# A change to a kernel

A Trainium2 kernel in raw Bass. Each change is traced through the code before it is run; then its result is given, and at the end why.

## The inputs

From the reference program:

~~~python
D_MODEL = 1024
BATCH = 1
SEQ = 1024
DEPTH = 2
DEC_BATCH = 1
DEC_SEQ = 64
PAST_LEN = 256
CHUNK = 64
Q_BLOCK = 128
N_EVEN = (DEPTH + 1) // 2
N_ODD = DEPTH // 2
HEAD_DIM = 64
H_A = 4
DK_A = HEAD_DIM
DV_A = 2 * HEAD_DIM
H_B = 8
DK_B = HEAD_DIM
H_C = D_MODEL // HEAD_DIM
C_PAST_CHUNKS = 8
C_BAND_PAST = C_PAST_CHUNKS * CHUNK
REL_CLIP = 256
D_FF = 4 * D_MODEL
NORM_EPS = 1e-6
A_QK = H_A * 2 * DK_A
A_V = H_A * DV_A
B_QK = H_B * DK_B
D_IN_EVEN = 2 * A_QK + A_V + 3 * B_QK + H_B
D_MIX = A_V + B_QK
NEG_INF = -1e30
kernel_name = 'hybrid_streaming_encoder_step'
_drawn_inputs = setup_inputs
def setup_inputs(seed: int = 0) -> dict:
    key = jax.random.key(seed)
    ks = jax.random.split(key, 32)
    def nrm(k, shape, scale=1.0):
        return scale * jax.random.normal(k, shape, jnp.float32)
    w_c = min(C_BAND_PAST, PAST_LEN)
    return {
        'x_prompt': nrm(ks[0], (BATCH, SEQ, D_MODEL)),
        'x_sample': nrm(ks[1], (DEC_BATCH, DEC_SEQ, D_MODEL)),
        'cache_a_k': nrm(ks[2], (N_EVEN, DEC_BATCH, PAST_LEN, H_A, 2 * DK_A)),
        'cache_a_v': nrm(ks[3], (N_EVEN, DEC_BATCH, PAST_LEN, H_A, DV_A)),
        'cache_b_k': nrm(ks[4], (N_EVEN, DEC_BATCH, PAST_LEN, H_B, DK_B)),
        'cache_b_v': nrm(ks[5], (N_EVEN, DEC_BATCH, PAST_LEN, H_B, DK_B)),
        'cache_b_logf': jax.nn.log_sigmoid(2.0 + nrm(ks[6], (N_EVEN, DEC_BATCH, PAST_LEN, H_B), 0.5)),
        'cache_c_k': nrm(ks[7], (N_ODD, DEC_BATCH, w_c, H_C, HEAD_DIM)),
        'cache_c_v': nrm(ks[8], (N_ODD, DEC_BATCH, w_c, H_C, HEAD_DIM)),
        'w_in_even': nrm(ks[9], (N_EVEN, D_MODEL, D_IN_EVEN), D_MODEL ** -0.5),
        'b_forget': 2.0 + nrm(ks[10], (N_EVEN, H_B), 0.1),
        'lam_q1': nrm(ks[11], (N_EVEN, DK_A), 0.1),
        'lam_k1': nrm(ks[12], (N_EVEN, DK_A), 0.1),
        'lam_q2': nrm(ks[13], (N_EVEN, DK_A), 0.1),
        'lam_k2': nrm(ks[14], (N_EVEN, DK_A), 0.1),
        'subln_g': 1.0 + nrm(ks[15], (N_EVEN, DV_A), 0.05),
        'w_out_even': nrm(ks[16], (N_EVEN, D_MIX, D_MODEL), D_MIX ** -0.5),
        'w_in_odd': nrm(ks[17], (N_ODD, D_MODEL, 3 * D_MODEL), D_MODEL ** -0.5),
        'rel_bias': nrm(ks[18], (N_ODD, H_C, 2 * REL_CLIP + 1), 0.5),
        'w_out_odd': nrm(ks[19], (N_ODD, D_MODEL, D_MODEL), D_MODEL ** -0.5),
        'g_pre_mix': 1.0 + nrm(ks[20], (DEPTH, D_MODEL), 0.05),
        'g_post_mix': 1.0 + nrm(ks[21], (DEPTH, D_MODEL), 0.05),
        'g_pre_ffn': 1.0 + nrm(ks[22], (DEPTH, D_MODEL), 0.05),
        'g_post_ffn': 1.0 + nrm(ks[23], (DEPTH, D_MODEL), 0.05),
        'w_ffn_up': nrm(ks[24], (DEPTH, D_MODEL, D_FF), D_MODEL ** -0.5),
        'w_ffn_down': nrm(ks[25], (DEPTH, D_FF, D_MODEL), D_FF ** -0.5),
    }
def setup_inputs(seed=0):
    import zlib
    import numpy as np
    out = dict(_drawn_inputs(seed))
    spreads = {}
    factors = {}
    for name, (base, spread) in spreads.items():
        noise = np.random.default_rng([zlib.crc32(name.encode()), seed]).standard_normal(out[name].shape)
        drawn = base * np.exp(spread * noise) if base else spread * noise
        out[name] = __import__('jax').numpy.asarray(drawn.astype(out[name].dtype))
    for name, factor in factors.items():
        out[name] = (out[name] * factor).astype(out[name].dtype)
    return out
~~~

## The kernel

This version passes the check below. Parts that the changes do not touch are left out, as marked.

~~~python
import concourse.bass as bass
from concourse import mybir
from contextlib import ExitStack, contextmanager
P = 128
D_MODEL, D_FF = 1024, 4096
KT_D = D_MODEL // P
N_PROMPT, N_SAMPLE, N_CACHE = 1024, 64, 256
TOK = N_PROMPT + N_SAMPLE
CHUNKS = [(0, 384), (384, 384), (768, 320)]
GROUPS = 8
FF_GROUPS = 8
KCOLS = N_PROMPT + N_CACHE + N_SAMPLE
# ... lines 13 to 23 stand in the diff
PRODUCTS["last"] = ([(t, 3 * o + m) for o in range(7) for t in range(3) for m in range(3)] + [(t, m) for t in range(3) for m in range(3 * KT_D - 3, 3 * KT_D)]
                    + [(t, m) for t in range(3, 8) for m in range(3 * KT_D)])
def slot_products(kind, s):
    p0, p1 = SLOT_END[kind][s - 1] if s else 0, SLOT_END[kind][s]
    if (kind, s) == ("last", 1):
        return p0, p1, p1
    return p0, p0 + (min(VALUES_AT, p1) if s == 0 else (p1 - p0) * 11 // 20), p1
def steps_in(kind, s):
    p0, _, p1 = slot_products(kind, s)
# ... lines 33 to 37 left out
def block_of(kind, b):
    if b == SAMPLE:
        n = N_CACHE + N_SAMPLE
        return N_PROMPT, N_PROMPT, n, {"A": 1024 - 3 * P, "B": N_PROMPT, "C": C_BAND - 3 * P}[kind]
    n = P * (b + 1) if kind != "C" else min(C_BAND, P * (b + 1))
    k0 = P * (b + 1) - n
    return P * b, k0, n, {"A": 1024 - n, "B": k0, "C": C_BAND - n}[kind]
def banks_of(n):
    return -(-n // 512)
def key_tiles(kind, b):
    _, k0, n, _ = block_of(kind, b)
    first = SAMPLE if b == SAMPLE else k0 // P
    return [(o, min(P, n - o), first + o // P) for o in range(0, n, P)]
class Section:
    def __init__(self, kind, layer, reps, per, units=0, att="", g0=0, proj=False, f=0, last=False, nxt=0):
        self.kind, self.layer, self.reps, self.per = kind, layer, reps, per
        self.units = units
# ... lines 55 to 61 stand in the diff
    def blocks(self, s):
# ... lines 63 to 68 stand in the diff
    def end(self, name):
        return self.base.get(name, 0) + self.per.get(name, 0) * self.reps
    def pick(self, i, first, per):
        return first if self.reps == 1 else i * per + first
STAGE = [0, 1, 2, 0]
def stage_loads(units):
    return {f"ld{s}": 16 * sum(STAGE[u] == s for u in units) for s in range(3)}
# ... lines 76 to 81 left out
FROM_ONE = ("S", "ttr", "T", "tA", "tD", "pv", "oe", "oa", "ot", "ost")
def make_sections():
# ... lines 84 to 100 left out
    for layer in (0, 1):
# ... lines 102 to 113 left out
        for f, reps in ((0, 1), (1, FF_GROUPS - 2), (FF_GROUPS - 1, 1)):
            last = f == FF_GROUPS - 1
# ... lines 116 to 127 left out
def section(kind, layer, last=False):
# ... lines 129 to 163 left out
    at = [(t, c, what) for what, ticks in plan[engine].items() for c, t in enumerate(ticks)]
# ... lines 165 to 167 left out
    return sum(SQUARES[k] for k in range(1, n)) + t
# ... lines 169 to 175 left out
def build_program(nc, x_in, w_in, gains_in, subg_in, bf_in, lam_in, kcache, vcache, logf_cache, alibi, rel_bias,
# ... lines 177 to 180 left out
    with ctx:
        spot = [-(-nc.sbuf_base // 32) * 32]
        def place(name, offset, shape, dt=f32, size=4):
# ... lines 184 to 187 left out
        def own(name, shape, dt=f32, size=4):
            t, spot[0] = place(name, spot[0], shape, dt, size)
            return t
        XH, XL = own("XH", [P, 8 * TOK], f32r), own("XL", [P, 8 * TOK], f32r)
        WH = [own(f"WH{s}", [P, 8 * P], f32r) for s in range(4)]
        WL = [own(f"WL{s}", [P, 8 * P], f32r) for s in range(4)]
        WS = [own(f"WS{s}", [P, 8 * P]) for s in range(3)]
        ident, ones = own("ident", [P, P]), own("ones", [P, P])
# ... lines 196 to 206 stand in the diff
        r, xb = spot[0], 8 * TOK * 4
        assert r % 64 == 0
        XRES, _ = place("XRES", r, [P, 8 * TOK])
        U, _ = place("U", r, [P, 8 * TOK], f32r)
        ACC, z = place("ACC", r + xb, [P, 8 * TOK])
        QT, z1 = place("QT", z, [P, TOK])
        KT, z1 = place("KT", z1, [P, KCOLS])
        VT, z1 = place("VT", z1, [P, TOK])
        TU, z2 = place("TU", z, [P, 2, 384])
        TS, _ = place("TS", z2, [P, 2, 384])
        SQ, z1 = place("SQ", z1, [P, 2, 384])
        OC0, _ = place("OC0", z, [P, KT_D * CHUNKS[0][1]])
        PSO = RB
        PSX, z1 = place("PSX", z1, [P, 384])
        DG, z1 = place("DG", z1, [P, 2, 384])
        Qh, a = place("Qh", r, [P, QCOLS], f32r)
# ... lines 223 to 225 left out
        V, a = place("V", a, [P, 11, P])
        BIAS, a = place("BIAS", a, [P, 2, KCOLS])
        f0 = a
        PR, a = place("PR", a, [P, 2, 2, N_PROMPT])
        PT, a = place("PT", a, [P, 2, 8, P])
# ... lines 231 to 233 left out
        ZF, _ = place("ZF", f0, [8, KCOLS])
        FA, _ = place("FA", f0 + KCOLS * 4, [8, KCOLS])
# ... lines 236 to 241 left out
        NC, _ = place("NC", f0 - KCOLS * 4, [8, KCOLS])
        RB0, _ = place("RB0", z + (TOK + KCOLS + 384) * 4, [16, 513])
        RB1, _ = place("RB1", z + (2 * TOK + KCOLS) * 4, [16, 768])
        x_scr = [nc.dram_tensor(f"x_scr{n}", (P, 8 * TOK), f32).ap() for n in range(3)]
# ... lines 246 to 249 left out
        ps = ctx.enter_context(nc.psum_tensor("ps", [P, 8, 512], f32))
# ... lines 251 to 260 left out
        sem = {n: semaphore(n) for n in names}
# ... lines 262 to 282 left out
        def norms_over(eng, first_attention):
            n = 0 if first_attention.layer == 0 else 2
            for name, each in (("hl", 2), ("ps", 1), ("rbc", 1)):
                wait(eng, name, each * (nth_of(n, 2, "pre") + 1))
            for c in range(3):
# ... lines 288 to 296 stand in the diff
            if full < len(tiles):
                out.append((PT[0:N_SAMPLE, m, t + full, :], both(m)[0:N_SAMPLE, (t + full) * P:(t + full + 1) * P]))
            return out
        def queries(kind, b):
            q0 = block_of(kind, b)[0]
            return slice(q0, q0 + (N_SAMPLE if b == SAMPLE else P))
# ... lines 303 to 305 left out
        def _(sp):
# ... lines 307 to 322 left out
            for dst, src in ((ident, ident_in), (below, below_in), (above, above_in), (subg, subg_in), (bF, bf_in)):
                sp.dma_start(dst[:, :], src).then_inc(sem["const"], 16)
# ... lines 325 to 331 left out
            for sec in SECTIONS:
# ... lines 333 to 338 left out
                        sp.wait_ge(sem["ps"], 3)
# ... lines 340 to 344 left out
                elif sec.kind == "ATT":
# ... lines 346 to 363 left out
                    def values(sec, i):
                        wait(sp, "pv", sec.at(i, "pv"))
                        sp.dma_start(V[:, 8:10, :], vcache[sec.g0 + i, :, :, :]).then_inc(sem["vc"], 16)
                    for i in range(sec.reps):
# ... lines 368 to 383 left out
                        wait(sp, "evD", sec.at(i, "evD"))
# ... lines 385 to 387 left out
                        if sec.proj:
                            for u in range(3):
                                load_unit(sec, i, u, u, 3)
                            sp.wait_ge(sem["qkhi"], sec.at(i, "qkhi", 2))
# ... lines 392 to 429 left out
        def _(pool):
# ... lines 431 to 434 left out
            def norm(n, c, what):
                o, w = CHUNKS[c]
                cols = slice(8 * o, 8 * (o + w))
                if what == "post_load" and n in (2, 4):
                    pool.wait_ge(sem["D"], section("FF", n // 2 - 1, True).at(None, "D", 12 + (8 * (c + 1) if n == 2 else 0)))
                    pool.wait_ge(sem[f"xst{c}"], 16 * (n - 1))
                    dst = ct(XRES, c, 0, 8) if n == 2 else ct(XH, c, 0, 8).bitcast(f32)
                    pool.dma_start(dst, x_scr[n - 2][:, cols]).then_inc(sem[f"xl{c}"], 16)
                elif what in ("post_pow", "pre_pow"):
# ... lines 444 to 446 left out
                    pool.tensor_tensor(RS[:, :], ST[:, :], halfpow[:, :], ALU.pow).then_inc(sem["pw"], 1)
# ... lines 448 to 461 left out
                    pool.tensor_copy(PSO[:, o:o + w], SQ[:, t % 2, 0:w]).then_inc(sem["sum"], 1)
                else:
                    pool.wait_ge(sem["sum"], squares_at(n, t))
                    pool.tensor_tensor(PSO[:, o:o + w], PSO[:, o:o + w], SQ[:, t % 2, 0:w], ALU.add).then_inc(sem["sum"], 1)
# ... lines 466 to 470 left out
            pool.wait_ge(sem["ps"], 3)
            pool.memset(ZZ[:, :], 0.0).then_inc(sem["zz"], 1)
            for sec in SECTIONS:
# ... lines 474 to 516 left out
                elif sec.kind == "OUT":
                    n = 1 + 2 * sec.layer
                    for c, (t0, w) in enumerate(CHUNKS):
                        if c == 0:
                            pool.wait_ge(sem["S"], sec.at(None, "S"))
# ... lines 522 to 525 left out
                        src = x_in if n == 1 else x_scr[1]
                        pool.dma_start(ct(XRES, c, 0, 8), src[:, 8 * t0:8 * (t0 + w)]).then_inc(sem[f"xl{c}"], 16)
# ... lines 528 to 551 left out
        def _(act):
            def hi_unit(sec, i, k, u, uses, release):
# ... lines 554 to 556 left out
                act.copy(WH[u][:, :], WS[st][:, :]).then_inc(sem["whi"], 1)
            def norm(n, c, what):
                w = CHUNKS[c][1]
                h = int(what[-1]) if what[-1].isdigit() else 0
                if what == "pre_rb":
                    j = JOBS.index((n, c, "pre"))
                    act.wait_ge(sem["rb"], j + 1)
                    act.copy(RB[:, CHUNKS[c][0]:CHUNKS[c][0] + w], ps[:, 6 + j % 2, 0:w]).then_inc(sem["rbc"], 1)
# ... lines 565 to 588 left out
            def square(n, t, src):
                wait(act, "sum", squares_at(n, t - 1))
# ... lines 591 to 602 left out
            act.copy(WH[0][:, 0:4 * P], WS[0][:, 0:4 * P]).then_inc(sem["wha"], 1)
# ... lines 604 to 607 left out
            act.copy(WH[0][:, 4 * P:], WS[0][:, 4 * P:]).then_inc(sem["whi"], 1)
# ... lines 609 to 630 left out
            for sec in SECTIONS:
                if sec.kind == "T0":
                    if sec.layer == 0:
# ... lines 634 to 637 left out
                        act.activation(FA[:, 0:TOK], FA[:, 0:TOK], ACT.Exp, scale=-1.0).then_inc(sem["fexp"], 1)
                        act.wait_ge(sem["fexp"], 1)
                        act.activation(FA[:, 0:TOK], FA[:, 0:TOK], ACT.Ln, bias=1.0).then_inc(sem["flog"], 1)
# ... lines 641 to 644 left out
                elif sec.kind == "ATT":
                    kind = sec.att
                    if sec.g0 % GROUPS == 0:
                        norms_over(act, sec)
                        act.wait_ge(sem["lam"], 1)
                        act.wait_ge(sem["evD"], sec.base["evD"] - 2)
                        act.copy(Qh[:, 0:TOK], QT[:, :]).then_inc(sem["qkhi"], 1)
                        act.wait_ge(sem["evD"], sec.base["evD"] - 1)
                        act.wait_ge(sem["kc"], sec.base["kc"])
                        before = SECTIONS[SECTIONS.index(sec) - 1]
                        act.copy(Kh[:, :], KT[:, :]).then_inc(sem["qkhi"], 1)
                        if sec.layer == 0:
                            hi_unit(before, None, 1, 1, 1, before.at(None, "D", 10))
# ... lines 658 to 665 stand in the diff
                        def empty_turned(k):
                            act.wait_ge(sem["T"], sec.at(i, "T", k + 2))
# ... lines 668 to 674 stand in the diff
                            act.wait_ge(sem["ot"], sec.at(i, "ot", sec.until(sec.spot(k)[0] + 1)))
                            if k == 0:
                                act.wait_ge(sem["ost"], sec.at(i, "ost"))
                            q, o = queries(kind, sec.order[k]), 2 * P * sec.spot(k)[1] + P
                            act.activation(OT[:, q], ps[:, 6, o:o + q.stop - q.start], ACT.Copy, scale=subg[:, 0:1])\
                                .then_inc(sem["oa"], 1)
                        def output_hi(c, o):
                            n = 1 + c if c else o // 6
                            act.wait_ge(sem[f"os{n}"], sec.at(i, f"os{n}", 16))
                            act.copy(ct(XH, c, o), ct(XL, c, o).bitcast(f32)).then_inc(sem["ohi"], 1)
                        def last_output_hi(c):
# ... lines 686 to 688 left out
                            act.copy(ct(XH, c, 7), OT[:, t0:t0 + w]).then_inc(sem["o7h"], 1)
                        def empty_step(t):
# ... lines 691 to 695 left out
                            act.copy(oc0(t), ps[:, (0, 1, 7)[t % 3], 0:CHUNKS[0][1]]).then_inc(sem["evA"], 1)
# ... lines 697 to 707 left out
                        def values():
                            act.wait_ge(sem["T"], sec.at(i, "T", 1))
                            act.copy(V[0:N_SAMPLE, SAMPLE + 2, :], ps[0:N_SAMPLE, 1, 0:P])
                            act.copy(V[:, 0:4, :].rearrange("p t q -> p (t q)"), ps[:, 6, :]).then_inc(sem["tA"], 1)
                        for s in range(len(sec.slots) + 2):
# ... lines 713 to 716 left out
                            for k in sec.blocks(s):
                                exps(k, 0)
                                exps(k, 1)
                            if s == 0 and sec.proj:
                                values()
                            if kind == "A":
                                for k in sec.blocks(s - 3):
                                    empty_output(k)
                            if not sec.proj:
                                if s == 8:
                                    next_weights(7)
                                empty_steps(s, False)
# ... lines 729 to 742 stand in the diff
                            else:
                                if s in (4, 7, 10):
                                    last_output_hi((s - 4) // 3)
# ... lines 746 to 753 left out
                        if kind == "A":
                            for k in sec.blocks(len(sec.slots) - 1):
# ... lines 756 to 775 left out
                else:
                    with runs(act, sec) as i:
                        for t in range(12):
                            c, u = t // 4, t % 4
                            w = CHUNKS[c][1]
                            act.wait_ge(sem["evD"], sec.at(i, "evD", t + 1))
# ... lines 782 to 793 left out
                        for t in range(12):
# ... lines 795 to 798 left out
                            for v in (2 * t, 2 * t + 1) if sec.last else ():
                                act.wait_ge(sem["evD"], sec.at(i, "evD", 12 + v + 1))
# ... lines 801 to 811 left out
        def _(dve):
            def norm(n, c, what):
# ... lines 814 to 816 left out
                full, rest = w // P, w % P
# ... lines 818 to 827 left out
                    dve.tensor_tensor(PSX[:, 0:w], ct(ACC, c, 0), ct(ACC, c, 1), ALU.add).then_inc(sem["ps"], 1)
# ... lines 829 to 843 left out
                elif (n, c) == (4, 2) and step in ("m0", "a0", "m1", "a1"):
# ... lines 845 to 849 left out
                    if step[0] == "m":
                        for k1 in (k, k + 2):
                            acc = ct(ACC, c, k1, 2).rearrange("p (k w) -> p k w", k=2)
                            dve.tensor_tensor(acc, acc, ps[:, 6 + j % 2:7 + j % 2, 0:w].to_broadcast([P, 2, w]), ALU.mult).then_inc(sem["ym"], 1)
                            dve.wait_ge(sem["ym"], k1 // 2 + 1)
                            dve.tensor_tensor(ct(ACC, c, k1, 2), ct(ACC, c, k1, 2), ct(XH, c, k1, 2).bitcast(f32), ALU.add).then_inc(sem["ya"], 1)
# ... lines 856 to 897 left out
            def empty_qkv(c, u, bank):
                t0, w = CHUNKS[c]
                if u == 0:
                    dve.scalar_tensor_tensor(out=QT[:, t0:t0 + w], in0=bank[:, 0:w], scalar=-0.125, in1=RB[:, t0:t0 + w],
                                             op0=ALU.mult, op1=ALU.mult).then_inc(sem["evD"], 1)
                elif u == 1 and c < 2:
                    dve.tensor_tensor(KT[:, t0:t0 + w], bank[:, 0:w], RB[:, t0:t0 + w], ALU.mult).then_inc(sem["evD"], 1)
                elif u == 1:
                    dve.tensor_tensor(KT[:, t0:N_PROMPT], bank[:, 0:N_PROMPT - t0], RB[:, t0:N_PROMPT], ALU.mult)
                    dve.tensor_tensor(KT[:, N_PROMPT + N_CACHE:], bank[:, N_PROMPT - t0:w], RB[:, N_PROMPT:TOK], ALU.mult)\
                        .then_inc(sem["evD"], 1)
                else:
                    dve.tensor_tensor(VT[:, t0:t0 + w], bank[:, 0:w], RB[:, t0:t0 + w], ALU.mult).then_inc(sem["evD"], 1)
# ... lines 911 to 944 left out
            dve.tensor_scalar(subg[:, :], subg[:, :], 1.0 - LAM_INIT, None, ALU.mult).then_inc(sem["lam"], 1)
            for sec in SECTIONS:
                if sec.kind == "T0" and sec.layer == 0:
# ... lines 948 to 976 left out
                    dve.tensor_scalar(ZF[:, 0:TOK], ZF[:, 0:TOK], bF[:, 0:1], None, ALU.add).then_inc(sem["fz"], 1)
# ... lines 978 to 983 left out
                    dve.tensor_tensor(nlam[:, :], LP[:, 1:2], LP[:, 0:1], ALU.subtract).then_inc(sem["lam"], 1)
                    dve.wait_ge(sem["lam"], 2)
                    dve.tensor_scalar(nlam[:, :], nlam[:, :], -LAM_INIT, None, ALU.add).then_inc(sem["lam"], 1)
# ... lines 987 to 1011 left out
                elif sec.kind == "ATT":
# ... lines 1013 to 1017 left out
                    def low_queries(n):
                        dve.wait_ge(sem["qkhi"], n)
                        dve.tensor_tensor(Ql[:, 0:TOK], QT[:, :], Qh[:, 0:TOK].bitcast(f32), ALU.subtract).then_inc(sem["qklo"], 1)
                    def low_keys(n):
                        dve.wait_ge(sem["qkhi"], n)
                        dve.tensor_tensor(Kl[:, :], KT[:, :], Kh[:, :].bitcast(f32), ALU.subtract).then_inc(sem["qklo"], 1)
                    if sec.g0 % GROUPS == 0:
# ... lines 1025 to 1027 left out
                        low_queries(sec.base.get("qkhi", 0) + 1)
                        low_keys(sec.base.get("qkhi", 0) + 2)
# ... lines 1030 to 1034 left out
                        low_weights(sec.loaded - 1, 2)
                        if sec.layer == 0:
                            scan(N_PROMPT, KCOLS)
                            dve.wait_ge(sem["rels"], 16)
# ... lines 1039 to 1065 stand in the diff
                                cols = queries(kind, sec.order[k])
                                dve.tensor_copy(OT[:, cols], ps[:, 6, o:o + cols.stop - cols.start]).then_inc(sem["oe"], 1)
                                return
                            on = ON[:, e, :]
# ... lines 1070 to 1073 left out
                            dve.wait_ge(sem["ri"], sec.at(i, "ri", k + 1))
                            dve.tensor_scalar(on, ps[:, 6, o:o + P], RI[:, q:q + 1], None, ALU.mult).then_inc(sem["oe"], 1)
                            dve.wait_ge(sem["oe"], sec.at(i, "oe", k + 1))
                            dve.tensor_tensor_reduce(out=SQ[:, 0, 0:P], in0=on, in1=on, scale=1.0 / P, scalar=EPS,
# ... lines 1078 to 1085 stand in the diff
                            if kind != "A":
                                for m in range(2):
                                    dve.tensor_scalar(weights[m], weights[m], RI[:, q + m:q + m + 1], None, ALU.mult).then_inc(sem["sc"], 1)
                            else:
                                dve.scalar_tensor_tensor(out=CS[:, e:e + 1], in0=L[:, q:q + 1], scalar=RI[:, q + 1:q + 2],
                                                         in1=nlam[:, 0:1], op0=ALU.mult, op1=ALU.mult).then_inc(sem["cs"], 1)
                                dve.wait_ge(sem["cs"], sec.at(i, "cs", k + 1))
                                dve.scalar_tensor_tensor(out=weights[0], in0=weights[1], scalar=CS[:, e:e + 1], in1=weights[0],
                                                         op0=ALU.mult, op1=ALU.add).then_inc(sem["comb"], 1)
                        def empty_dense(t):
                            u, c = t // 3, t % 3
                            dve.wait_ge(sem["D"], sec.at(i, "D", t + 1))
                            if u == 0:
                                dve.wait_ge(sem["qkhi"], sec.at(i, "qkhi", 1))
                            elif u == 1:
                                dve.wait_ge(sem["qkhi"], sec.at(i, "qkhi", 2))
                                dve.wait_ge(sem["kst"], sec.at(i, "kst", 16))
                            else:
                                dve.wait_ge(sem["vst"], sec.at(i, "vst", 16))
                                dve.wait_ge(sem["T"], sec.at(i, "T", 1))
# ... lines 1106 to 1124 left out
                        for s in range(len(sec.slots) + 2):
                            if s < len(sec.slots):
                                wait(dve, "T", sec.at(i, "T", 1 + sec.until(s - 1) if s >= 2 else 0))
# ... lines 1128 to 1130 left out
                            if s == 0:
                                dve.wait_ge(sem["T"], sec.at(i, "T", 1))
                                for o in range(-1, 3):
                                    if o == 0:
                                        dve.tensor_copy(V[:, 4:8, :].rearrange("p t q -> p (t q)"), ps[:, 7, :]).then_inc(sem["tD"], 1)
# ... lines 1136 to 1143 left out
                            if kind != "A":
                                for k in sec.blocks(s - 1):
# ... lines 1146 to 1148 left out
                            for k in sec.blocks(s):
                                sums(k)
                            if not sec.proj and s in (4, 8, 10):
# ... lines 1152 to 1155 left out
                                    .then_inc(sem["o7l"], 1)
                            if kind == "A":
                                if s == 8:
# ... lines 1159 to 1168 stand in the diff
                            if sec.proj:
                                for t in steps_in(sec.pace, s):
                                    empty_dense(t)
# ... lines 1172 to 1181 left out
                elif sec.kind == "FF":
                    with runs(dve, sec) as i:
                        for t in range(12):
# ... lines 1185 to 1192 left out
                            dve.scalar_tensor_tensor(out=TU[:, t % 2, 0:w], in0=ps[:, t % 6, 0:w], scalar=0.0, in1=RB[:, o:o + w],
                                                     op0=ALU.max, op1=ALU.mult).then_inc(sem["evD"], 1)
                            dve.wait_ge(sem["evD"], sec.at(i, "evD", t + 1))
# ... lines 1196 to 1202 left out
                        for t in range(12):
                            c, u = t // 4, t % 4
                            w = CHUNKS[c][1]
                            for v in (2 * t, 2 * t + 1):
                                dve.wait_ge(sem["D"], sec.at(i, "D", 12 + v + 1))
                                acc = ct(ACC, c, 2 * u + v % 2)
                                if sec.f == 0:
                                    dve.tensor_copy(acc, ps[:, v % 6, 0:w]).then_inc(sem["evD"], 1)
                                else:
                                    dve.wait_ge(sem["evD"], sec.at(i, "evD", v + 1 - 24))
                                    dve.tensor_tensor(acc, ps[:, v % 6, 0:w], acc, ALU.add).then_inc(sem["evD"], 1)
                            if sec.last and (sec.layer, t) == (1, 11):
# ... lines 1215 to 1218 left out
                                dve.wait_ge(sem["sum"], squares_at(4, 22))
                                dve.tensor_tensor(PSO[:, o:o + w], PSO[:, o:o + w], PSX[:, 0:w], ALU.add).then_inc(sem["sum"], 2)
# ... lines 1221 to 1228 left out
        def _(pe):
            def norm(n, c, what):
                part, step = what.split("_")
                w, j = CHUNKS[c][1], JOBS.index((n, c, part))
                if step == "stat":
                    if part == "post":
                        src = PSO[:, CHUNKS[c][0]:CHUNKS[c][0] + w]
                        if n % 2 and c == 0:
                            pe.wait_ge(sem["red"], 3 * (n // 2 + 1))
                        else:
                            pe.wait_ge(sem["sum"], squares_at(n, (0, 12, 16)[c] if n % 2 else 8 * (c + 1)))
                    else:
                        src = PSX[:, 0:w]
                        pe.wait_ge(sem["ps"], nth_of(n, c, "pre") + 1)
# ... lines 1243 to 1272 left out
            def weights(sec, i, u):
# ... lines 1274 to 1280 left out
            for sec in SECTIONS:
                if sec.kind == "T0":
                    if sec.layer == 0:
                        at = {(2, 12): (0, "stat"), (4, 0): (0, "bc"), (7, 0): (1, "stat"), (8, 0): (1, "bc"), (8, 12): (2, "stat"),
                              (9, 6): (2, "bc")}
                        for s in range(12):
# ... lines 1287 to 1289 left out
                            elif s >= 6:
                                pe.wait_ge(sem["evD"], 3 * ((s - 6) // 4) + (s - 6) % 4)
# ... lines 1292 to 1310 left out
                    for s in range(9 if sec.layer == 1 else 0):
                        c, u = s // 3, s % 3
                        wait(pe, "evD", sec.at(None, "evD", s - 5))
# ... lines 1314 to 1323 left out
                elif sec.kind == "ATT":
# ... lines 1325 to 1327 left out
                    with runs(pe, sec) as i:
# ... lines 1329 to 1331 left out
                        def scores(s):
# ... lines 1333 to 1335 left out
                            if s == 0:
                                pe.wait_ge(sem["qklo"], sec.at(i, "qklo", 2))
                            for k in sec.blocks(s):
# ... lines 1339 to 1351 stand in the diff
                                if kind == "B" and o + w == n:
                                    v = N_SAMPLE if sec.order[k] == SAMPLE else P
                                    for t in range(v // 64):
# ... lines 1355 to 1358 left out
                                for m in range(2):
                                    pe.matmul(out[m][:, 0:w], Qh[half[m], q], Kl[half[m], keys], start=False, stop=False)
                                for m in range(2):
                                    ins = pe.matmul(out[m][:, 0:w], Ql[half[m], q], Kh[half[m], keys], start=False, stop=True)
                                    if o + w == n:
                                        ins.then_inc(sem["S"], 1)
                        def turn_values():
                            pe.wait_ge(sem["oe"], sec.at(i, "oe"))
                            pe.wait_ge(sem["oa"], sec.at(i, "oa"))
                            pe.wait_ge(sem["evD"], sec.at(i, "evD"))
                            for t in range(8):
                                pe.transpose(ps[:, 6 + t // 4, t % 4 * P:(t % 4 + 1) * P], VT[:, t * P:(t + 1) * P], ident[:, :])
                            pe.transpose(ps[0:N_SAMPLE, 1, 0:P], VT[:, N_PROMPT:TOK], ident[:, :]).then_inc(sem["T"], 1)
                        def turn(s):
                            if s < len(sec.slots) - 1:
                                pe.wait_ge(sem["ttr"], sec.at(i, "ttr", 2 * sec.until(s + 2)))
# ... lines 1375 to 1393 stand in the diff
                                wait(pe, "oa", sec.at(i, "oa", sec.until(s - 1)))
                            if sec.order[k] == SAMPLE:
                                pe.wait_ge(sem["vc"], sec.at(i, "vc", 16))
                            tiles = key_tiles(kind, sec.order[k])
# ... lines 1398 to 1408 stand in the diff
                            s, j = sec.spot(k)
                            c = 2 * P * j + P
                            wait(pe, "oa", sec.at(i, "oa", sec.until(s)))
                            pe.wait_ge(sem["oe"], sec.at(i, "oe", sec.until(s + 2)))
                            pe.transpose(ps[:, 6, c:c + P], ON[:, 2 * (s % 2) + j, :], ident[:, :]).then_inc(sem["ot"], 1)
                        for s in range(len(sec.slots) + 2):
                            p0, turn_at, p1 = slot_products(sec.pace, s)
                            for p in range(p0, p1 + 1):
                                if s < len(sec.slots) and p == p0:
                                    scores(s)
                                if p == p0:
                                    for k in sec.blocks(s - 2):
# ... lines 1421 to 1432 left out
                                if sec.proj:
                                    c, u, bank = t % 3, t // 3, 7 if t == 8 else t % 2
                                    if m == 0:
                                        pe.wait_ge(sem["evD"], sec.at(i, "evD", {0: -2, 1: -1, 8: 0}.get(t, t - 1)))
# ... lines 1437 to 1440 left out
                                else:
                                    c, u, bank = 0, t % 4, (0, 1, 7)[t % 3]
                                    if m == 0 and t < 3:
                                        pe.wait_ge(sem["evD"], sec.at(i, "evD"))
# ... lines 1445 to 1459 left out
                elif sec.kind == "OUT":
                    pe.wait_ge(sem["evD"], sec.at(None, "evD"))
# ... lines 1462 to 1476 left out
                else:
                    with runs(pe, sec) as i:
                        for t in range(12):
# ... lines 1480 to 1482 left out
                            else:
                                pe.wait_ge(sem["evD"], sec.at(i, "evD", t - 5))
# ... lines 1485 to 1492 left out
                        for t in range(12):
# ... lines 1494 to 1498 left out
                            for v in (2 * t, 2 * t + 1):
                                pe.wait_ge(sem["evD"], sec.at(i, "evD", 7 + v))
# ... lines 1501 to 1507 left out
def kernel(**inputs):
# ... lines 1509 to 1563 left out
    for name, shape in outputs.items():
# ... lines 1565 to 1570 left out
    def rows(t, heads):
# ... lines 1572 to 1583 left out
~~~

## The check

Each version is built for the chip and then run in the instruction-level simulator with its race detector on. The run must end, and the outputs must be finite and agree with the reference within bounds. A version can fail by a data race, a semaphore race, a deadlock, NaN or inf, wrong values, a read of memory that it has not written, or a refusal by the build. The simulator fills memory that was never written with NaN and refuses most reads of bytes that still belong to an earlier tile.

## Change 1, to the kernel above

~~~diff
--- before.py
+++ after.py
@@ -13,11 +13,14 @@
 QCOLS = TOK + 64
 C_BAND = 640
 SAMPLE = 8
-SLOTS = [[7], [6], [5], [4], [3, 2], [1, SAMPLE], [0]]
+SLOTS = {"A": [[7], [6], [5], [4], [3, 2], [1, SAMPLE], [0]],
+         "B": [[7], [6], [5], [4], [3, 2, 0], [1, SAMPLE]],
+         "C": [[7], [6], [5], [4], [3, 2, 0], [1, SAMPLE]]}
+TILE_AT = [0, 4, 7]
 SLOTS_LAST = [[2], [1], [0], [5], [4], [3], [7], [6], [SAMPLE]]
 SLOT_END = {"A": [28, 56, 82, 106, 132, 156, 174, 194, 216],
-            "B": [28, 56, 82, 106, 132, 156, 174, 194, 216],
-            "C": [26, 50, 74, 98, 122, 146, 170, 194, 216],
+            "B": [28, 56, 82, 106, 146, 172, 194, 216],
+            "C": [26, 50, 74, 98, 146, 170, 194, 216],
             "last": [0, 14, 30, 46, 63, 85, 107, 129, 150, 171, 192]}
 VALUES_AT = 4
 PRODUCTS = {k: [(t, m) for t in range(9) for m in range(3 * KT_D)] for k in "ABC"}
@@ -55,7 +58,7 @@
         self.att, self.g0, self.proj = att, g0, proj
         self.f, self.last, self.nxt = f, last, nxt
         self.base, self.unit, self.loaded = {}, 0, 0
-        self.pace, self.slots = (att, SLOTS) if proj else ("last", SLOTS_LAST)
+        self.pace, self.slots = (att, SLOTS[att]) if proj else ("last", SLOTS_LAST)
         self.order = [b for slot in self.slots for b in slot]
     def until(self, s):
         return sum(len(slot) for slot in self.slots[:max(s, 0)])
@@ -63,6 +66,13 @@
         return range(self.until(s), self.until(s + 1)) if 0 <= s < len(self.slots) else ()
     def spot(self, k):
         return next((s, k - self.until(s)) for s in range(len(self.slots)) if k in self.blocks(s))
+    def tile(self, k):
+        return TILE_AT[self.spot(k)[1]]
+    def column(self, k):
+        return P * self.spot(k)[1] * (2 if self.att == "A" else 1)
+    def score(self, k, m=0):
+        s, j = self.spot(k)
+        return 6 * (s % 2) + 2 * j + m
     def at(self, i, name, k=0):
         v = self.base.get(name, 0) + k
         return v if self.reps == 1 else i * self.per.get(name, 0) + v
@@ -196,11 +206,13 @@
         below, above = own("below", [P, 192], bf16, 2), own("above", [P, 192], bf16, 2)
         G = own("G", [P, 8 * KT_D])
         RB = own("RB", [P, TOK])
-        subg, bF, nlam = own("subg", [P, 1]), own("bF", [8, 1]), own("nlam", [P, 1])
-        halfpow = own("halfpow", [P, 3])
+        bF = own("bF", [8, 1])
+        small = own("small", [P, 5])
+        subg, nlam, halfpow = small[:, 0:1], small[:, 1:2], small[:, 2:5]
         factors = own("factors", [P, 6])
         ST, RS = factors[:, 0:3], factors[:, 3:6]
-        NM, L, RI = (own(n, [P, 8]) for n in ("NM", "L", "RI"))
+        rows = own("rows", [P, 36])
+        NM, L, RI = (rows[:, 12 * n:12 * n + 12] for n in range(3))
         stats = own("stats", [P, 14])
         CS, MS, RSO = (stats[:, 4 * n:4 * n + 4] for n in range(3))
         hold = stats[:, 12:13]
@@ -288,9 +300,9 @@
                 wait(eng, f"xst{c}", 16 * n)
         def both(m):
             return ps[:, 2 + 2 * m:4 + 2 * m, :].rearrange("p b w -> p (b w)")
-        def turned(kind, b, j, m):
+        def turned(kind, b, t, m):
             tiles = key_tiles(kind, b)
-            full, t = sum(v == P for _, v, _ in tiles), 4 * j
+            full = sum(v == P for _, v, _ in tiles)
             out = []
             if full:
                 out.append((PT[:, m, t:t + full, :].rearrange("p t q -> p (t q)"), both(m)[:, t * P:(t + full) * P]))
@@ -658,8 +670,9 @@
                         hi_unit(before, None, 2, 2, 1, before.at(None, "D", 9 if sec.layer else 11))
                     with runs(act, sec) as i:
                         def exps(k, m):
-                            (s, j), n = sec.spot(k), block_of(kind, sec.order[k])[2]
-                            q, weights = 4 * (s % 2) + 2 * j + m, PR[:, s % 2, m, 512 * j:512 * j + n]
+                            (s, _), n = sec.spot(k), block_of(kind, sec.order[k])[2]
+                            q, o = sec.score(k, m), P * sec.tile(k)
+                            weights = PR[:, s % 2, m, o:o + n]
                             act.wait_ge(sem["ttr"], sec.at(i, "ttr", 2 * k + m + 1))
                             act.activation(weights, weights, ACT.Exp, bias=NM[:, q:q + 1], scale=-1.0, accum_out=L[:, q:q + 1])\
                                 .then_inc(sem["ex"], 1)
@@ -668,7 +681,7 @@
                             if k == 0:
                                 act.wait_ge(sem["fscan"], 2)
                                 act.wait_ge(sem["fst"], 32)
-                            for dst, src in turned(kind, sec.order[k], sec.spot(k)[1], 0):
+                            for dst, src in turned(kind, sec.order[k], sec.tile(k), 0):
                                 ins = act.copy(dst, src)
                             ins.then_inc(sem["tA"], 1)
                         def empty_output(k):
@@ -729,14 +742,14 @@
                             for k in sec.blocks(s - 1):
                                 empty_turned(k)
                             if sec.proj:
+                                if s == len(sec.slots) - 1:
+                                    act.wait_ge(sem["S"], sec.at(i, "S", 18))
+                                    act.wait_ge(sem["evD"], sec.at(i, "evD", 3))
+                                    act.copy(Qh[:, 0:TOK], QT[:, :]).then_inc(sem["qkhi"], 1)
                                 if s in (4, 5):
                                     u = s - 4
                                     hi_unit(sec, i, u, u, 1, sec.at(i, "D", 3 * u + 3))
-                                if s == 6:
-                                    act.wait_ge(sem["S"], sec.at(i, "S", 18))
-                                    act.wait_ge(sem["evD"], sec.at(i, "evD", 3))
-                                    act.copy(Qh[:, 0:TOK], QT[:, :]).then_inc(sem["qkhi"], 1)
-                                if s == 7:
+                                if s == len(sec.slots):
                                     act.wait_ge(sem["evD"], sec.at(i, "evD", 6))
                                     act.wait_ge(sem["kc"], sec.at(i, "kc", 16))
                                     act.copy(Kh[:, :], KT[:, :]).then_inc(sem["qkhi"], 1)
@@ -1039,27 +1052,27 @@
                     with runs(dve, sec) as i:
                         def scores(k, m):
                             _, _, n, b0 = block_of(kind, sec.order[k])
-                            s, j = sec.spot(k)
-                            q, bank = 4 * (s % 2) + 2 * j + m, 2 + 2 * m + j
+                            s, o = sec.spot(k)[0], P * sec.tile(k)
+                            q, bank, at = sec.score(k, m), 2 + 2 * m + o // 512, o % 512
                             dve.wait_ge(sem["ttr"], sec.at(i, "ttr", 2 * k + m))
                             dve.wait_ge(sem["S"], sec.at(i, "S", 2 * k + m + 1))
                             dve.memset(hold[:, :], 0.0)
                             nb = banks_of(n)
                             dve.tensor_tensor_reduce(
-                                out=PR[:, s % 2, m, 512 * j:512 * j + n].rearrange("p (b w) -> p b w", b=nb), in0=ps[:, bank:bank + nb, 0:n // nb],
+                                out=PR[:, s % 2, m, o:o + n].rearrange("p (b w) -> p b w", b=nb), in0=ps[:, bank:bank + nb, at:at + n // nb],
                                 in1=BIAS[:, 0 if kind == "A" else m, b0:b0 + n].rearrange("p (b w) -> p b w", b=nb), scale=1.0, scalar=3.0e38,
                                 op0=ALU.add, op1=ALU.min, accum_out=NM[:, q:q + 1]).then_inc(sem["ttr"], 1)
                         def empty_turned(k):
                             dve.wait_ge(sem["T"], sec.at(i, "T", k + 2))
                             if k == 0:
                                 dve.wait_ge(sem["fst"], 32)
-                            for dst, src in turned(kind, sec.order[k], sec.spot(k)[1], 1):
+                            for dst, src in turned(kind, sec.order[k], sec.tile(k), 1):
                                 ins = dve.tensor_copy(dst, src)
                             ins.then_inc(sem["tD"], 1)
                         def empty_output(k):
                             s, j = sec.spot(k)
                             dve.wait_ge(sem["pv"], sec.at(i, "pv", sec.until(s + 1)))
-                            q, o, e = 4 * (s % 2) + 2 * j, 2 * P * j, 2 * (s % 2) + j
+                            q, o, e = sec.score(k), sec.column(k), 2 * (s % 2) + j
                             if kind != "A":
                                 if k == 0:
                                     dve.wait_ge(sem["ost"], sec.at(i, "ost"))
@@ -1078,8 +1091,8 @@
                                                      op0=ALU.mult, op1=ALU.add, accum_out=MS[:, e:e + 1]).then_inc(sem["ms"], 1)
                         def sums(k):
                             (s, j), n = sec.spot(k), block_of(kind, sec.order[k])[2]
-                            q, e = 4 * (s % 2) + 2 * j, 2 * (s % 2) + j
-                            weights = [PR[:, s % 2, m, 512 * j:512 * j + n] for m in range(2)]
+                            q, e, o = sec.score(k), 2 * (s % 2) + j, P * sec.tile(k)
+                            weights = [PR[:, s % 2, m, o:o + n] for m in range(2)]
                             dve.wait_ge(sem["ex"], sec.at(i, "ex", 2 * k + 2))
                             dve.reciprocal(RI[:, q:q + 2], L[:, q:q + 2]).then_inc(sem["ri"], 1)
                             dve.wait_ge(sem["ri"], sec.at(i, "ri", k + 1))
@@ -1159,10 +1172,10 @@
                                     low_keys(sec.at(i, "qkhi", 4))
                                 for k in sec.blocks(s - 2):
                                     normed(k)
-                            if sec.proj and s == 6:
+                            if sec.proj and s == len(sec.slots) - 1:
                                 low_unit(0)
                                 low_queries(sec.at(i, "qkhi", 3))
-                            if sec.proj and s == 7:
+                            if sec.proj and s == len(sec.slots):
                                 low_unit(1)
                                 if kind != "A":
                                     low_keys(sec.at(i, "qkhi", 4))
@@ -1339,13 +1352,13 @@
                                 block_scores(k)
                         def block_scores(k):
                             q0, k0, n, _ = block_of(kind, sec.order[k])
-                            j = sec.spot(k)[1]
+                            bank, at = 2 + sec.tile(k) // 4, sec.tile(k) % 4 * P
                             if sec.order[k] == SAMPLE:
                                 pe.wait_ge(sem["pad"], 2 * (sec.layer + 1))
                             half = [slice(0, 64), slice(64, P)]
                             w = n // banks_of(n)
                             for b, o in enumerate(range(0, n, w)):
-                                out = [ps[:, 2 + 2 * m + j + b, :] for m in range(2)]
+                                out = [ps[:, bank + 2 * m + b, at:512] for m in range(2)]
                                 q, keys = slice(q0, q0 + P), slice(k0 + o, k0 + o + w)
                                 for m in range(2):
                                     pe.matmul(out[m][:, 0:w], Qh[half[m], q], Kh[half[m], keys], start=True, stop=False)
@@ -1375,19 +1388,18 @@
                             else:
                                 emptied(1 + sec.until(s))
                             for k in sec.blocks(s):
-                                j = sec.spot(k)[1]
+                                a = sec.tile(k)
                                 if kind == "A":
                                     pe.wait_ge(sem["comb"], sec.at(i, "comb", k + 1))
                                 else:
                                     pe.wait_ge(sem["sc"], sec.at(i, "sc", 2 * k + 2))
                                 for m in range(1 if kind == "A" else 2):
                                     for n, (o, v, _) in enumerate(key_tiles(kind, sec.order[k])):
-                                        ins = pe.transpose(both(m)[0:v, (4 * j + n) * P:(4 * j + n + 1) * P],
-                                                           PR[:, s % 2, m, 512 * j + o:512 * j + o + v], ident[:, :])
+                                        ins = pe.transpose(both(m)[0:v, (a + n) * P:(a + n + 1) * P],
+                                                           PR[:, s % 2, m, a * P + o:a * P + o + v], ident[:, :])
                                 ins.then_inc(sem["T"], 1)
                         def outputs(k):
-                            s, j = sec.spot(k)
-                            c = 2 * P * j
+                            s, a, c = sec.spot(k)[0], sec.tile(k), sec.column(k)
                             emptied(k + 2)
                             wait(pe, "oe", sec.at(i, "oe", sec.until(s)))
                             if kind == "A":
@@ -1398,11 +1410,11 @@
                             for n, (o, v, t) in enumerate(tiles):
                                 ends = dict(start=n == 0, stop=n == len(tiles) - 1)
                                 if kind == "A":
-                                    ins = pe.matmul(ps[:, 6, c:c + P], PT[0:v, 0, 4 * j + o // P, :], V[0:v, t, :], **ends)
+                                    ins = pe.matmul(ps[:, 6, c:c + P], PT[0:v, 0, a + o // P, :], V[0:v, t, :], **ends)
                                     continue
                                 for m in range(2):
                                     f = slice(64 * m, 64 * m + 64)
-                                    ins = pe.matmul(ps[f, 6, c:c + P], V[0:v, t, f], PT[0:v, m, 4 * j + o // P, :], **ends)
+                                    ins = pe.matmul(ps[f, 6, c:c + P], V[0:v, t, f], PT[0:v, m, a + o // P, :], **ends)
                             ins.then_inc(sem["pv"], 1)
                         def turn_output(k):
                             pe.wait_ge(sem["on2"], sec.at(i, "on2", k + 1))
~~~

### Trace

1. The hunks, in order.
- Constants: `SLOTS` becomes a dict. Kinds B and C get `[3, 2, 0]` and six slots. `TILE_AT = [0, 4, 7]`. `SLOT_END` for B and C has 8 entries.
- `Section`: slots are chosen by `att`. New helpers are `tile`, `column` and `score`.
- Allocation: `small` [P,5] holds subg, nlam and halfpow. `rows` [P,36] holds NM, L and RI.
- `turned`: takes a tile number instead of j.
- ACT: `exps` and `empty_turned` use the new offsets. The Qh copy moves to `s == len(sec.slots) - 1`, the Kh copy to `s == len(sec.slots)`.
- DVE: `scores`, `empty_turned`, `empty_output` and `sums` use the new offsets. The low parts move with the Qh and Kh copies.
- PE: `block_scores`, `turn` and `outputs` address tiles in PSUM banks 2 to 5 and columns in bank 6.

2. Slot shapes for B and C. Slot 4 has k=4 (block 3, n=512), k=5 (block 2, n=384) and k=6 (block 0, n=128). Tiles are 0-3, 4-6 and 7, eight in all, which fits PR's 1024 columns and PT's 8 tiles. Slot 5 has k=7 (block 1, n=256, tiles 0-1) and k=8 (SAMPLE, n=320, tiles 4-6). All 9 blocks appear once, so S still ends at 18 and the per-section counts hold.

3. Are the `rows` indices in range? `6 * (s % 2) + 2 * j + m` peaks at 6+4+1 = 11, and each of NM, L and RI is 12 wide. `RI[:, q:q+2]` with q=10 ends at 12. `L`'s accumulator write and the reciprocal are on distinct columns per block. Before, four columns per parity would have overflowed into the other parity with j=2; now they do not.

4. Small tensors. `small[:, 0:1]` is written by the subg DMA, `small[:, 1:2]` by the nlam ops, and `small[:, 2:5]` is halfpow, still 3 wide for `ST`. The bytes are disjoint, every offset is 4-byte aligned, and the names that were used still exist. The growth is a few dozen bytes per partition; the full total cannot be formed.

5. Bank 6 outputs. For B and C `column` gives 0, 128, 256, each P wide, under 512. Blocks are issued one after another, so a `start` that clears the bank's bits meets only finished groups; the two m halves lie in different quadrants. Does DVE read the bank while PE fills the next column? `dve.wait_ge(sem["pv"], sec.at(i, "pv", sec.until(s + 1)))` waits for the whole slot, 7 for slot 4. The next slot's writes wait `"oe", ... sec.until(s)`. Closed at bank level.

6. `e = 2 * (s % 2) + j` reaches 2 or 4 with j=2. ON, CS and MS use e only when `kind == "A"`, whose slots have at most two blocks. Harmless.

7. Moved ACT copies. For B the Qh copy is at s=5, waiting S 18 and evD 3. PE issues `scores(5)` at the start of its iteration 5, so S reaches 18. Product tiles 0-2 end at product 72, well before 146. The Kh copy at s=6 waits evD 6; tiles 0-5 end at product 144, inside slot 4. `hi_unit` at s=5 follows the Qh copy, while DVE's `low_unit(0)` needs the unit converted at s=4. No cycle appears in the printed lines. For A, `len(sec.slots) - 1` is 6 and `len` is 7, as before; the two moved blocks and `s in (4, 5)` never coincide there.

8. Scores in slot 4, banks. `bank, at = 2 + sec.tile(k) // 4, sec.tile(k) % 4 * P`.
- k=4: bank 2 for m=0, bank 4 for m=1, columns 0:512.
- k=5: bank 3 and bank 5, columns 0:384.
- k=6: tile 7, bank 2+1 = 3 and bank 5, columns 384:512.

So blocks 2 and 0 share banks 3 and 5. The accumulating groups themselves are safe: k=5 ends before k=6 starts, and a start clears bits and leaves data.

9. Can DVE read bank 3 for k=5 while PE writes it for k=6? PE runs `for k in sec.blocks(s): block_scores(k)`. In `block_scores` the only printed wait is for SAMPLE's pad; four lines in the B mask branch are left out, but for kind C that branch is not entered. So for C, PE goes from k=5's last matmul straight into k=6's `start=True` matmul on `ps[:, 3, 384:512]`. DVE's `scores(5, 0)` waits only `S` at 2*5+0+1 = 11, which the k=5 m=0 matmul increments, and `ttr` 10, its own queue's count. It then reads `ps[:, 3:4, 0:384]`. After S reaches 11, PE has one k=5 matmul left in bank 5 and then writes bank 3. Nothing orders that read against those writes. Likewise `scores(5, 1)` waits S 12 and reads bank 5 while k=6 m=1 writes it.

10. Are the columns enough protection? They are disjoint, but the Trainium skill's PSUM page says two engines on one bank and quadrant at once collide even at disjoint columns, and that the guard must be by bank × quadrant. All four quadrants are used here. In the old slots each block of a pair had its own bank (`2 + 2 * m + j`), and bank 6 is guarded per slot (step 5), so this sharing is new.

11. The transposes repeat it. `turn(4)` writes k=5 to tiles 4-6 and signals T = 7; k=6's transposes then write tile 7, again banks 3 and 5. Its wait is `sc` at 14, which concerns DVE's sums, not evacuation. ACT's `empty_turned(5)` waits T ≥ 7 and copies from `both(0)`, bank 3; DVE's does the same in bank 5. PE may be writing the k=6 tiles then. The slot-level `emptied(...)` before the loop over blocks is only in the last slot's branch; `turn(4)` waits `ttr` 18 there, which concerns the scores.

12. Does anything else in slot 4 order it by timing? DVE first handles k=4 with two 512-column reads, so the score overlap may be narrow on one schedule, but timing makes no order, and no semaphore wait that would make one here is printed. Kind C needs no unseen line in `block_scores`.

13. `V`, PT and PR reuse. PE issues `outputs` of slot s-2 before `turn` of slot s-1, so the T increments that release PT's rewriting come after the reads; tile 7 follows the same path.

14. Weighing. Index widths, semaphore totals, the shortened loop and the moved copies hold. The one fault is banks 3 and 5 shared by blocks 2 and 0 of slot 4, with PE writing while DVE or ACT may read, first in the scores and again in the transposes. The forecast is a data race of the PSUM bank kind; the doubt is whether the detector judges by bank or by bytes, since the bytes are disjoint and values would come out right.

Verdict before the run: it fails with a data race (chance of passing: 35 in 100).

### Result

The version failed with a data race.

~~~text
PsumBankConflict: PSUM bank conflict (core 0): DVE READ(ps) and the earlier PE WRITE(ps) both use PSUM bank 3, partitions 0-31, and nothing orders them: the earlier instruction is PE instruction #2146 and engine DVE is only synchronized with PE instructions through #2136.
Prior Instruction I-9491 :  PE Matmult out=[dt.float32@ps_set+1920:[[4096, 128], [1, 128]]] in=[dt.float32r@Kh_87_set:[[1344, 64], [1, 128]], dt.float32r@Ql_86_set:[[1152, 64], [1, 128]]] start_tensor_calc=False stop_tensor_calc=True tile_size=(64, 128) tile_position=(0, 0)  update:S[s_S]++1
Current Instruction I-4725 : DVE TENSOR_TENSOR_REDUCE_ADD_MIN out=[dt.float32@PR_91_set+512:[[4096, 128], [1, 384]], dt.float32@rows_71_set+2:[[36, 128], [1, 1]]] in=[dt.float32@ps_set+1536:[[4096, 128], [1, 384]], dt.float32@BIAS_90_set:[[2688, 128], [1, 384]], 300000000000000000000000000000000000000, 1] isa_opcode=174 verify=True op_name=TENSOR_TENSOR_REDUCE_ADD_MIN rd1_en=True subdim=0 shape=CustomDveShape.TTSS imm2=0.0 row=2 perf_max=0 stateful=False 
~~~

## Trying a fix

Step 9 found it: PE #2146 is k=6's write at 1920, bank 3 column 384; DVE I-4725 is k=5's read at 1536. PE needs `ttr` 12 before k=6's scores. Step 11's transposes need the `emptied` wait too.

~~~diff
--- before.py
+++ after.py
@@ -1354,4 +1354,6 @@
                             q0, k0, n, _ = block_of(kind, sec.order[k])
                             bank, at = 2 + sec.tile(k) // 4, sec.tile(k) % 4 * P
+                            if at:
+                                pe.wait_ge(sem["ttr"], sec.at(i, "ttr", 2 * k))
                             if sec.order[k] == SAMPLE:
                                 pe.wait_ge(sem["pad"], 2 * (sec.layer + 1))
@@ -1390,4 +1392,6 @@
                             for k in sec.blocks(s):
                                 a = sec.tile(k)
+                                if a % 4:
+                                    emptied(k + 1)
                                 if kind == "A":
                                     pe.wait_ge(sem["comb"], sec.at(i, "comb", k + 1))
~~~

Only k=6 of kinds B and C meets the new waits. `ttr` 12 follows both DVE reads of k=5; `emptied(7)` follows both copies of its transposes, if it counts as in `outputs`. Neither should need later PE work: the copies of k=5 wait for T 7 only. The risk is the left-out order of DVE's iteration, which could make a cycle, or a further race in the moved copies. The counts stay unchanged. Chance of passing: 73 in 100.

The patched version passed the check.

The run confirms that the waits order the pair and that no left-out line makes a cycle; the patched version was not run on a chip. The `emptied(k + 1)` hunk, which rests on a left-out definition, was not tested alone. The patch cures the fault and keeps the packing. It gives up the overlap of k=6's scores and transposes with DVE and ACT emptying k=5. For k=6's m=0 scores alone, `ttr` 11 would do.

## Why change 1 failed

The deciding rule is that two engines must be ordered by bank and quadrant, whatever the columns. It comes from the Trainium skill's PSUM page, which measured TensorE writes against VectorE reads at disjoint columns on trn2: an error and mostly wrong reads. An overlap would therefore harm a chip too (this kernel was not run there). Before the change, `2 + 2 * m + j` gave each block of a pair its own bank.

The trace in hindsight. The forecast was right. Steps 8 and 9 decided it. Step 9 argued from kind C; the reported pair is kind B, since its BIAS offset is 0 where C would give 256. The unprinted B mask lines evidently do not order the pair either.

Step 3, "peaks at 6+4+1 = 11" and "with q=10", is false: j=2 occurs only in even slot 4, so the peak is 6+2+1 = 9 and the largest `RI` start is 8. Step 6, "reaches 2 or 4", is false: e with j=2 is 2. Step 4's growth of "a few dozen bytes" is only that of the declared widths, 48 bytes; `assert r % 64 == 0` holds in both versions, so `r` moved by a multiple of 64 bytes or not at all.

Step 13 rests on left-out lines. The result settles step 14's doubt: the detector judges by bank and partitions. Step 11's second fault is real in the code, but no run reported it; the patched version closes it with `emptied(k + 1)`.

To carry over. When a change packs another block into a PSUM bank already used by its slot, check that the bank's reads and the later PE writes to the same quadrants of it in the slot are ordered one way or the other, for scores and transposes alike: either the reader waits for the last write, or the write waits for the earlier block's readers.
